# A change to a kernel

A Trainium2 kernel in raw Bass. Each change is traced through the code before it is run; then its result is given, and at the end why.

## The inputs

From the reference program:

~~~python
D_MODEL = 1024
BATCH = 1
SEQ = 2048
DEPTH = 1
CHUNK = 64
N_META = 16
HEAD_DIM = 64
A_HEADS = 8
A_KV_HEADS = 2
A_WINDOW = 128
A_WINDOW_CHUNKS = A_WINDOW // CHUNK
B_HEADS = 8
B_KV_RANK = 128
IDX_HEADS = 8
IDX_DIM = 64
TOPK_MAX = 256
B_Q_BLOCK = 64
D_FF = -(-8 * D_MODEL // (3 * 256)) * 256
DEEPNORM_ALPHA = (2 * DEPTH) ** 0.25
DEEPNORM_BETA = (8 * DEPTH) ** -0.25
A_Q = A_HEADS * HEAD_DIM
A_KV = A_KV_HEADS * HEAD_DIM
B_Q = B_HEADS * HEAD_DIM
IN_COLS = (A_Q, A_KV, A_KV, B_Q, B_KV_RANK, IDX_HEADS * IDX_DIM, IDX_DIM, IDX_HEADS, 2 * D_MODEL)
IN_WIDTH = sum(IN_COLS)
kernel_name = "hybrid_swa_sink_dsa_gated_deepnorm"
_drawn_inputs = setup_inputs
def setup_inputs(seed: int = 0) -> dict:
    key = jax.random.key(seed)
    ks = jax.random.split(key, 24)
    def nrm(k, shape, scale):
        return jax.random.normal(k, shape, jnp.float32) * scale
    beta = DEEPNORM_BETA
    return {
        "x": nrm(ks[0], (BATCH, SEQ, D_MODEL), 1.0),
        "meta_tokens": nrm(ks[1], (N_META, D_MODEL), 1.0),
        "ln0_g": 1.0 + nrm(ks[2], (D_MODEL,), 0.02),
        "ln0_b": nrm(ks[3], (D_MODEL,), 0.02),
        "w_in": nrm(ks[4], (DEPTH, D_MODEL, IN_WIDTH), D_MODEL ** -0.5),
        "b_gate": nrm(ks[5], (DEPTH, 2 * D_MODEL), 0.02),
        "kv_norm_g": 1.0 + nrm(ks[6], (DEPTH, B_KV_RANK), 0.02),
        "w_uk": nrm(ks[7], (DEPTH, B_HEADS, B_KV_RANK, HEAD_DIM), B_KV_RANK ** -0.5),
        "w_uv": nrm(ks[8], (DEPTH, B_HEADS, B_KV_RANK, HEAD_DIM), B_KV_RANK ** -0.5),
        "k_idx_g": 1.0 + nrm(ks[9], (DEPTH, IDX_DIM), 0.02),
        "k_idx_b": nrm(ks[10], (DEPTH, IDX_DIM), 0.02),
        "sinks": nrm(ks[11], (DEPTH, A_HEADS), 0.5),
        "w_o_a": nrm(ks[12], (DEPTH, A_Q, D_MODEL), A_Q ** -0.5 * beta),
        "w_o_b": nrm(ks[13], (DEPTH, B_Q, D_MODEL), B_Q ** -0.5 * beta),
        "w_out": nrm(ks[14], (DEPTH, D_MODEL, D_MODEL), D_MODEL ** -0.5 * beta),
        "ln1_g": 1.0 + nrm(ks[15], (DEPTH, D_MODEL), 0.02),
        "ln1_b": nrm(ks[16], (DEPTH, D_MODEL), 0.02),
        "w_ff_gate": nrm(ks[17], (DEPTH, D_MODEL, D_FF), D_MODEL ** -0.5),
        "w_ff_up": nrm(ks[18], (DEPTH, D_MODEL, D_FF), D_MODEL ** -0.5),
        "w_ff_down": nrm(ks[19], (DEPTH, D_FF, D_MODEL), D_FF ** -0.5 * beta),
        "ln2_g": 1.0 + nrm(ks[20], (DEPTH, D_MODEL), 0.02),
        "ln2_b": nrm(ks[21], (DEPTH, D_MODEL), 0.02),
    }
def setup_inputs(seed=0):
    import zlib
    import numpy as np
    out = dict(_drawn_inputs(seed))
    spreads = {}
    factors = {'meta_tokens': 8.0,
     'b_gate': 8.0,
     'kv_norm_g': 8.0,
     'k_idx_g': 5.134,
     'k_idx_b': 6.364,
     'sinks': 8.0,
     'ln1_g': 2.748,
     'ln1_b': 2.729,
     'ln2_g': 2.953,
     'ln2_b': 2.749}
    for name, (base, spread) in spreads.items():
        noise = np.random.default_rng([zlib.crc32(name.encode()), seed]).standard_normal(out[name].shape)
        drawn = base * np.exp(spread * noise) if base else spread * noise
        out[name] = __import__('jax').numpy.asarray(drawn.astype(out[name].dtype))
    for name, factor in factors.items():
        out[name] = (out[name] * factor).astype(out[name].dtype)
    return out
~~~

## The kernel

This version passes the check below. Parts that the changes do not touch are left out, as marked.

~~~python
from contextlib import ExitStack
import concourse.bass as bass
from concourse import mybir
ALU = mybir.AluOpType
ACT = mybir.ActivationFunctionType
AX = mybir.AxisListType.X
F32 = mybir.dt.float32
F32R = mybir.dt.float32r
I32 = mybir.dt.int32
BF16 = mybir.dt.bfloat16
P = 128
D = 1024
# ... lines 13 to 18 left out
DH = 64
TOPK = 256
DFF = 2816
FT = DFF // P
GROUP = 512
NG = SEQ // GROUP
TPG = GROUP // P
ALPHA = 2.0 ** 0.25
PAD = CHUNK
LP = L + PAD
BIG = 1e37
START = 1
MARK = -3e38
R_QA, R_KA, R_VA, R_QB, R_CB, R_QI, R_KI, R_WI, R_GATE = 0, 512, 640, 768, 1280, 1408, 1920, 1984, 2048
SPLIT_CHUNKS = 16
GATE_COL = 1992
FIRST_CHUNKS, KEY_CHUNKS = [4, 5, 10, 15, 11, 12, 13, 14], 4
# ... lines 36 to 38 left out
MANTISSA = 23
# ... lines 40 to 42 left out
STEPS = TILES * HEADS
# ... lines 44 to 48 left out
FIRST_STEP, LAST_STEP = -IDX_AHEAD - 7, max(HEADS * (2 * LATE - 2) + 10, STEPS - IDX_AHEAD + 1)
RELOAD_STEPS = 3
# ... lines 51 to 57 stand in the diff
    def __init__(self, nc, tag):
        super().__init__()
        self.nc, self.tag, self.all_sems = nc, tag, []
    def sb(self, name, shape, dt=F32):
        return self.enter_context(self.nc.sbuf_tensor(f"{self.tag}_{name}", shape, dt))
    def ps(self, name, shape):
        return self.enter_context(self.nc.psum_tensor(f"{self.tag}_{name}", shape, F32))
    def sem(self, name):
        self.all_sems.append(self.enter_context(self.nc.semaphore(f"{self.tag}_{name}")))
        return self.all_sems[-1]
    def begin(self, sp):
        for sem in self.all_sems:
            sp.sem_inc(sem, START)
    def sems(self, name, n=2):
        return [self.sem(f"{name}{i}") for i in range(n)]
# ... lines 73 to 90 left out
def piece_steps():
    def columns(n):
        m, (t, h), q = n + IDX_AHEAD, divmod(n, HEADS), (n + HEADS) // (2 * HEADS)
        index = width(m // HEADS) + 200 if 0 <= m < STEPS else 0
# ... lines 95 to 125 left out
def project_and_select(nc, x, meta_tokens, ln0_g, ln0_b, w_in, b_gate, kv_norm_g, k_idx_g, k_idx_b, h0, proj, v_nat, h_kept, c_kept, dist_kept, late_score, w_uk, wuk_t):
    c_nat_kept, c_hi_kept, c_lo_kept = c_kept
    with Scope(nc, "pj") as s:
# ... lines 129 to 143 left out
        with Scope(nc, "ln") as a:
# ... lines 145 to 152 left out
            stats = [a.sb(f"stats{u}", [P, 2, 6]) for u in range(2)]
            mean_var = [a.sb(f"mv{u}", [P, 2]) for u in range(2)]
            var_eps = [a.sb(f"ve{u}", [P, 1]) for u in range(2)]
            rstd = [a.sb(f"rstd{u}", [P, 1]) for u in range(2)]
# ... lines 157 to 163 left out
            var_ready, rstd_ready, centered, scaled, h_ready = a.sem("var_ready"), a.sem("rstd_ready"), a.sem("centered"), a.sem("scaled"), a.sem("h_ready")
# ... lines 165 to 185 left out
            with nc.Block() as block:
                @block.sync
                def _(sp):
# ... lines 189 to 199 left out
                    def store_sum(k):
                        g, c = SUMS[k]
                        row, col = FIRST_CHUNKS[c] * P, PAD + first_column(g)
# ... lines 203 to 243 left out
                def _(pool):
# ... lines 245 to 248 left out
                    def inverse_root(i):
                        n, u = TOKENS[i][1], i % 2
                        pool.wait_ge(var_ready, i + 1 + START)
                        pool.tensor_tensor(rstd[u][0:n, :], var_eps[u][0:n, :], half_ln[0:n, :], ALU.pow).then_inc(rstd_ready, 1)
                    def add_shift(i):
                        n = TOKENS[i][1]
                        pool.wait_ge(scaled, i + 1 + START)
                        pool.tensor_tensor(hb[i % 3][0:n, :], hb[i % 3][0:n, :], shift[0:n, :], ALU.add).then_inc(h_ready, 1)
                        pool.drain()
# ... lines 258 to 329 left out
                def _(act):
# ... lines 331 to 333 left out
                    def scale(i):
                        n, u = TOKENS[i][1], i % 2
                        act.wait_ge(centered, i + 1 + START)
                        act.wait_ge(rstd_ready, i + 1 + START)
                        act.activation(hb[i % 3][0:n, :], hb[i % 3][0:n, :], ACT.Copy, scale=rstd[u][0:n, :]).then_inc(scaled, 1)
# ... lines 339 to 370 left out
        with Scope(nc, "se") as a:
            w_hi, w_lo = [first_hi, a.sb("w_hi", [P, KT, P], F32R)], [first_lo, a.sb("w_lo", [P, KT, P], F32R)]
            row = [a.sb(f"row{v}", [P, GROUP]) for v in range(3)]
            bias_rows = a.sb("bias_rows", [SPLIT_CHUNKS, P])
            ki_hi = a.sb("ki_hi", [P, L], F32R)
            kg, bias, stats, mean_var = a.sb("kg", [P, DH]), a.sb("bias", [P, SPLIT_CHUNKS]), a.sb("stats", [P, 6]), a.sb("mv", [P, 2])
            square, var_eps = a.sb("square", [P, 1]), a.sb("ve", [P, 2])
            ki_lo = a.sb("ki_lo", [P, L], F32R)
            kb, rstd, neg_scale, undo = a.sb("kb", [P, DH]), a.sb("rstd", [P, 2]), a.sb("neg_scale", [P, HEADS // 2]), a.sb("undo", [P, 2])
# ... lines 380 to 419 left out
            def search_a(n, half):
                q, at = divmod(n + HEADS, 2 * HEADS)
                return (q + 1, 2 * at - 1 + half) if 0 <= q < LATE - 1 else (None, None)
            def search_b(n, half):
                q, at = divmod(n, 2 * HEADS)
# ... lines 425 to 438 left out
            with nc.Block() as block:
# ... lines 440 to 521 left out
                def _(pool):
# ... lines 523 to 527 left out
                    def low_part(k, quarters=range(4)):
                        for e in quarters:
                            if e == 0:
                                pool.wait_ge(hi_ready, k + 1 + START)
                            of = slice(2 * e, 2 * e + 2)
# ... lines 533 to 540 left out
                    def inverse_root(j):
                        rows = KEY_TILES[j][1]
                        pool.wait_ge(var_ready, j + 1 + START)
                        pool.tensor_tensor(rstd[0:rows, :], var_eps[0:rows, :], half[0:rows, :], ALU.pow).then_inc(rstd_ready, 1)
# ... lines 545 to 565 left out
                    def judge(q, c, r):
# ... lines 567 to 591 left out
                        else:
# ... lines 593 to 595 left out
                            if i < MANTISSA - 1:
                                pool.tensor_tensor(one(cand, c), one(base, c), one(step, c), ALU.add).then_inc(cand_ready[c], 1)
                                pool.drain()
                                after = min(i + 2, MANTISSA - 1)
# ... lines 600 to 660 left out
                def _(pe):
# ... lines 662 to 693 left out
                    def index(m, b):
                        t, h = divmod(m, HEADS)
                        i = idx_at[m, b]
                        a0, wb = cuts(t)[b]
                        if h == 0 and b == 0:
                            pe.wait_ge(qi_lo, t + 1 + START)
                            pe.wait_ge(key_lo, t + 2 + START)
                        if i >= 2:
                            pe.wait_ge(rel_ready, i - 1 + START)
                        for a in range(0, wb, 512):
                            n = min(512, wb - a)
                            cols = slice(a0 + a, a0 + a + n)
                            pe.matmul(big_i[i % 2][:, a:a + n], qi_2[t % 2][:, h, :], ki_hi[:, cols], start=True, stop=False)
                            last = pe.matmul(big_i[i % 2][:, a:a + n], qi_2[t % 2][:, h, :], ki_lo[:, cols], start=False, stop=True)
                        last.then_inc(idx_ready, 1)
# ... lines 709 to 729 left out
                def _(act):
# ... lines 731 to 737 left out
                    def evacuate(u):
# ... lines 739 to 744 left out
                        else:
                            at = chunk - SPLIT_CHUNKS
# ... lines 747 to 804 left out
                    act.activation(w_idx[:, :, :], back[:, 0:TILES * HEADS].rearrange("p (t h) -> p t h", h=HEADS), ACT.Copy,
                                   scale=HEADS ** -0.5 * DH ** -0.5)
# ... lines 807 to 837 left out
                def _(dve):
                    def normalize(j):
                        n = KEY_TILES[j][1]
                        dve.wait_ge(square_ready, j + 1 + START)
                        dve.bn_stats(stats[0:n, :], nat[0:n, 2 * P:2 * P + DH])
                        dve.drain()
                        dve.bn_aggr(mean_var[0:n, :], stats[0:n, :])
                        dve.drain()
                        dve.tensor_scalar(var_eps[0:n, 1:2], mean_var[0:n, 1:2], 1e-5, None, ALU.add)
                        dve.tensor_scalar(var_eps[0:n, 0:1], square[0:n, :], 1.0 / P, 1e-6, ALU.mult, ALU.add)
                        dve.drain()
                        dve.sem_inc(var_ready, 1)
                        dve.wait_ge(rstd_ready, j + 1 + START)
                        if j >= 2:
                            dve.wait_ge(n_stored[j % 2], 16 * (j // 2) + START)
                        if j >= 2:
                            dve.wait_ge(back_ready, j - 1 + START)
                        dve.scalar_tensor_tensor(out=cn[j % 2][0:n, :], in0=nat[0:n, 0:P], scalar=rstd[0:n, 0:1], in1=cg[0:n, :], op0=ALU.mult, op1=ALU.mult)
                        dve.tensor_scalar(kn[j % 2][0:n, 1, :], nat[0:n, 2 * P:2 * P + DH], mean_var[0:n, 0:1], rstd[0:n, 1:2], ALU.subtract, ALU.mult)
                        dve.drain()
                        dve.tensor_tensor(kn[j % 2][0:n, 1, :], kn[j % 2][0:n, 1, :], kg[0:n, :], ALU.mult)
                        dve.drain()
                        dve.tensor_tensor(kn[j % 2][0:n, 0, :], kn[j % 2][0:n, 1, :], kb[0:n, :], ALU.add)
                        dve.drain()
                        dve.tensor_copy(kn[j % 2][0:n, 1, :], kn[j % 2][0:n, 0, :]).then_inc(norm_ready, 1)
# ... lines 863 to 997 left out
                    for n in range(FIRST_STEP, LAST_STEP + 1):
# ... lines 999 to 1008 left out
                        t, at = selected(n)
# ... lines 1010 to 1025 left out
def attention(nc, proj, v_nat, wuk_t, w_uv, sinks, attn, c_kept, dist_kept, score, done_with):
    c_nat_kept, c_hi_kept, c_lo_kept = c_kept
    with Scope(nc, "at") as s:
# ... lines 1029 to 1134 left out
        with nc.Block() as block:
# ... lines 1136 to 1200 left out
            def _(pool):
# ... lines 1202 to 1252 left out
                def judge(q, c, r):
# ... lines 1254 to 1278 left out
                    else:
# ... lines 1280 to 1282 left out
                        if i < MANTISSA - 1:
                            pool.tensor_tensor(one(cand, c), one(base, c), one(step, c), ALU.add).then_inc(cand_ready[c], 1)
                            pool.drain()
                            after = min(i + 2, MANTISSA - 1)
# ... lines 1287 to 1342 left out
            def _(pe):
# ... lines 1344 to 1366 left out
                def window_logits(t, n):
# ... lines 1368 to 1370 left out
                    for h in range(4 * n, 4 * n + 4):
                        r = slice(h % 2 * DH, h % 2 * DH + DH)
                        at = h % 2 * 512 + h // 2 % 2 * 256
# ... lines 1374 to 1480 left out
            def _(act):
# ... lines 1482 to 1484 left out
                def latent_exp(n):
# ... lines 1486 to 1488 left out
                    act.activation(u_b[n % 3][:, 0:width(t)], u_b[n % 3][:, 0:width(t)], ACT.Exp, bias=min_b[:, c, len(blocks(t)) - 1:len(blocks(t))],
                                   scale=-1.0, accum_out=den_b[:, c:c + 1]).then_inc(p_ready, 1)
# ... lines 1491 to 1587 left out
            def _(dve):
# ... lines 1589 to 1741 left out
                dve.sem_inc(const_ready, 1)
# ... lines 1743 to 1761 left out
def mix_and_ffn(nc, proj, attn, h0, h1_turned_d, h1_nat, comb, f_kept, down_comb, w_o_a, w_o_b, w_out, ln1_g, ln1_b, w_gate, w_up, w_down,
                ln2_g, ln2_b, out, outer):
    with Scope(nc, "ff") as s:
        ident = s.sb("ident", [P, P])
        ln = [s.sb(f"ln{n}", [P, D]) for n in range(2)]
        resid_all = s.sb("resid", [P, 2 * TPG, D])
# ... lines 1768 to 1771 left out
        with Scope(nc, "ff_rounded") as r:
            ring = r.sb("ring", [P, RING, 2, GROUP], F32R)
            pairs = [r.sb(f"pair{q}", [P, 2, 4, GROUP], F32R) for q in range(len(PRODUCTS))]
            a_ring = r.sb("a_ring", [P, RING, 2, GROUP], F32R)
        w_o_first = s.sb("w_o", [P, KT // 2, D])
        with Scope(nc, "ff_mixing") as r:
            att = r.sb("att", [P, KT, GROUP])
            beneath = r.sb("beneath", [P, 10 * CELL])
            gates_all, turned_all = r.sb("gates", [P, 4, GROUP]), r.sb("turned", [P, 4, GROUP])
        f_q = [s.sb(f"f_q{u}", [P, FT // 2, GROUP]) for u in range(5)]
# ... lines 1782 to 1787 stand in the diff
        resid = [resid_all[:, TPG * u:TPG * u + TPG, :] for u in range(2)]
        att_hi, att_lo, mix_lo, mix_hi = [both(pairs[1 + u]) for u in range(4)]
        w_all = pairs[5][:, :, :, :].rearrange("p e k c -> p e (k c)")
        w_hi, w_lo = [[w_all[:, e, u * D:u * D + D] for u in range(2)] for e in range(2)]
# ... lines 1792 to 1806 left out
        w_o_loaded = s.sems("w_o_loaded", KT // 2)
        w_loaded, hi_ready, lo_ready, w_used = s.sems("w_loaded"), s.sems("hi_ready"), s.sems("lo_ready"), s.sems("w_used")
        att_loaded, att_hi_ready, att_lo_ready, h0_loaded = s.sems("att_loaded"), s.sem("att_hi_ready"), s.sem("att_lo_ready"), s.sem("h0_loaded")
        gates_loaded, gates_used = s.sems("gates_loaded"), s.sems("gates_used")
        mix_ready, mix_hi_ready, mix_lo_ready = s.sem("mix_ready"), s.sem("mix_hi_ready"), s.sem("mix_lo_ready")
        pair_free = s.sems("pair_free", TPG)
        sums_ready = s.sem("sums_ready")
        var_ready, rstd_ready = s.sem("var_ready"), s.sem("rstd_ready")
        h1_ready, h1_turned, h1_stored, nat_stored = s.sem("h1_ready"), s.sem("h1_turned"), s.sem("h1_stored"), s.sem("nat_stored")
        job_loaded, job_done, job_stored = s.sems("job_loaded"), s.sem("job_done"), s.sems("job_stored")
        h_loaded, h_hi_ready, h_lo_ready = s.sems("h_loaded"), s.sem("h_hi_ready"), s.sem("h_lo_ready")
        raw_loaded, sum_ready, f_hi_ready, f_lo_ready = s.sems("raw_loaded", 3), s.sems("sum_ready"), s.sem("f_hi_ready"), s.sem("f_lo_ready")
        product_ready, snapped, corner_ready, silu_ready, feat_ready = (s.sem("product_ready"), s.sem("snapped"), s.sem("corner_ready"),
                                                                        s.sem("silu_ready"), s.sem("feat_ready"))
        feat_stored = s.sems("feat_stored", 3)
        fsum_ready, fsum_stored = s.sem("fsum_ready"), s.sems("fsum_stored", 4)
# ... lines 1823 to 1828 stand in the diff
        def loaded1(g, c):
            return 16 * (KT // 2 * g + c // 2 + 1)
# ... lines 1831 to 1847 left out
        for a in range(TPG):
            for i, item in enumerate(x for p, x in order if p == a):
                pair_at[item] = (a, i)
# ... lines 1851 to 1856 stand in the diff
        SLOTS = len(f_q)
        H_JOBS = {(0, 1 + k): ("h", 1, k) for k in range(TPG)}
        W_JOBS = {(0, 5 + k): ("w", 0, k) for k in range(5)} | {(1, 1 + k): ("w", 0, 5 + k) for k in range(NI - 5)}
        JOBS = [("h", 0, k) for k in range(TPG)] + list((H_JOBS | W_JOBS).values())
        job_of = H_JOBS | W_JOBS
        LATE_JOBS = TPG + len([at for at in job_of if at[0] == 0])
# ... lines 1863 to 1872 left out
        def d_operand(n, k):
            return f_q[n % SLOTS][:, k, :]
# ... lines 1875 to 1878 left out
                    "S3": comb[p, 2][:, ks, :], "A22": comb[p, 1][:, ks, :], "S4": h1_turned_d[2 * p + 1][:, late, :]}[PRODUCTS[q]]
        def b_source(q, k):
# ... lines 1881 to 1886 stand in the diff
            return d // NI // NQ, d // NI % NQ, d % NI
        with nc.Block() as block:
            @block.sync
            def _(sp):
                s.begin(sp)
                outer.begin(sp)
# ... lines 1893 to 1896 left out
                def load_gates(g, n):
# ... lines 1898 to 1901 left out
                    for b in range(2):
                        row = n * P + R_GATE + b * D
                        sp.dma_start(gates[u][:, b, :], proj[row:row + P, g * GROUP + PAD + META:(g + 1) * GROUP + PAD + META]).then_inc(gates_loaded[u], 16)
# ... lines 1905 to 1954 left out
                def load_raw(j):
                    it, m = divmod(j, 2)
                    if j >= 3:
                        sp.wait_ge(f_lo_ready, f_step((j - 3) // 2, NQ - 1, (j - 3) % 2) + 1 + START)
# ... lines 1959 to 1966 left out
                def store_feature(it, at, c):
                    sp.wait_ge(feat_ready, 4 * it + at + 1 + START)
                    p, k = divmod(it, NI)
                    sp.dma_start(f_kept[p, DOWN.index(("A11", "A22", "A12")[c])][:, k, :], quadrant(it, c)).then_inc(feat_stored[c], 16)
                def store_sum(it, j):
                    sp.wait_ge(fsum_ready, 4 * it + j + 1 + START)
                    p, k = divmod(it, NI)
                    sp.dma_start(f_kept[p, DOWN.index(FSUMS[j])][:, k, :], fsums[:, j, :]).then_inc(fsum_stored[j], 16)
                def load_product(n):
                    if n >= SLOTS:
                        sp.wait_ge(a_lo_ready, (n - SLOTS + 1) * NI + START)
                    sp.dma_start(f_q[n % SLOTS][:, :, :], f_kept[n // NQ, n % NQ]).then_inc(fq_loaded[n % SLOTS], 16)
                def features_kept(its):
                    for c in range(3):
                        sp.wait_ge(feat_stored[c], 16 * its + START)
                    for j in range(4):
                        sp.wait_ge(fsum_stored[j], 16 * its + START)
                def load_b(d):
                    p, q, k = of_step(d)
                    if d >= RING:
                        sp.wait_ge(b_lo_ready, d - RING + 1 + START)
                    else:
                        sp.wait_ge(f_lo_ready, f_step(NPASS * NI - 2, NQ - 1, 1) + 1 + START)
# ... lines 1990 to 1995 stand in the diff
                load_gates(0, 0)
                load_gates(0, 1)
                load_w_o(1)
                for n, v in enumerate((ln1_g, ln1_b)):
                    sp.dma_start(ln[n][:, :], v.to_broadcast([P, D])).then_inc(ln_loaded, 16)
# ... lines 2001 to 2064 left out
                for d in range(D_STEPS):
                    p, q, k = of_step(d)
                    n = NQ * p + q
                    if d + RING < D_STEPS:
                        load_b(d + RING)
                    if d in (1, 2):
                        store_sum(NPASS * NI - 1, 2 * d - 2)
                        store_sum(NPASS * NI - 1, 2 * d - 1)
                    if d == 3:
                        features_kept(NPASS * NI)
                        sp.wait_ge(nat_stored, 16 * NG + START)
# ... lines 2076 to 2087 stand in the diff
                    sp.wait_ge(out_stored[h], 16 * TPG * NPASS + START)
            @block.gpsimd
            def _(pool):
                pool.memset(half[:, :], -0.5)
                make_identity(nc, pool, ident, const_ready)
                pool.drain()
# ... lines 2094 to 2105 left out
                def inverse_root(stage, a):
                    pool.wait_ge(var_ready, TPG * stage + a + 1 + START)
                    pool.tensor_tensor(rstd[:, a:a + 1], var_eps[:, a:a + 1], half[:, :], ALU.pow).then_inc(rstd_ready, 1)
                def combine(i):
# ... lines 2110 to 2120 left out
                    pool.sem_inc(job_done, 1)
                def low_weight(step):
                    it, q, m = split_step(step)
                    pool.wait_ge(f_hi_ready, step + 1 + START)
                    pool.tensor_tensor(ring[:, step % RING, 1, :].rearrange("p (k c) -> p k c", c=P), f_operand(it, q, m),
                                       f32(ring[:, step % RING, 0, :]).rearrange("p (k c) -> p k c", c=P), ALU.subtract).then_inc(f_lo_ready, 1)
# ... lines 2127 to 2132 stand in the diff
                    for n in range(KT):
                        if g and n < TPG:
                            inverse_root(g - 1, n)
# ... lines 2136 to 2147 left out
                for step in range(F_STEPS):
                    it, r = divmod(step, PER_IT)
                    if it == 0 and r in (2, 4, 6, 8):
                        inverse_root(NG - 1, r // 2 - 1)
                    if step + LEAD < F_STEPS:
                        low_weight(step + LEAD)
                    if divmod(it, NI) in job_of and r == 7:
                        combine(JOBS.index(job_of[divmod(it, NI)]))
                for d in range(LEAD):
                    low_b(d)
                for d in range(D_STEPS):
# ... lines 2159 to 2170 stand in the diff
                    if b >= 2 * KT:
                        g, b = g + 1, b - 2 * KT
# ... lines 2173 to 2182 left out
                    else:
                        act.wait_ge(w_loaded[u], loaded1(g, b - KT) + START)
                        act.wait_ge(w_used[u], use1(g, b) + START)
                        act.activation(w_hi[u], raw[u], ACT.Copy).then_inc(hi_ready[u], 1)
                def high_att(g, k):
# ... lines 2188 to 2190 left out
                    act.activation(att_hi[:, k, :], att[:, k, :], ACT.Copy).then_inc(att_hi_ready, 1)
                def high_mix(g, n):
                    act.wait_ge(mix_ready, KT * g + n + 1 + START)
                    act.activation(mix_hi[:, n, :], mixed[n % 2], ACT.Copy).then_inc(mix_hi_ready, 1)
# ... lines 2195 to 2234 left out
                def high_weight(step):
# ... lines 2236 to 2246 left out
                    act.activation(ring[:, step % RING, 0, :].rearrange("p (k c) -> p k c", c=P), f_operand(it, q, m), ACT.Copy).then_inc(f_hi_ready, 1)
                def snapshot(step):
# ... lines 2249 to 2254 left out
                    act.activation(snap[:, 2 * m + (q == 2), :], bank[:, Z + m, :], ACT.Copy).then_inc(snapped, 1)
                def silu(it, nth, c):
                    if c == 0:
                        if it == 1:
                            act.wait_ge(nat_stored, 16 * NG + START)
                        elif it:
                            act.wait_ge(feat_stored[c], 16 * (it - 1) + START)
                            act.wait_ge(fsum_ready, 4 * (it - 1) + START)
                    elif it:
                        if c < 3:
                            act.wait_ge(feat_stored[c], 16 * it + START)
# ... lines 2266 to 2275 left out
                def high_a(d):
                    p, q, k = of_step(d)
                    n = NQ * p + q
                    act.wait_ge(fq_loaded[n % SLOTS], 16 * (n // SLOTS + 1) + START)
                    if d < RING:
                        act.wait_ge(f_lo_ready, F_STEPS + START)
                    else:
                        act.wait_ge(d_used, d - RING + 1 + START)
                    act.activation(a_ring[:, d % RING, 0, :], d_operand(n, k), ACT.Copy).then_inc(a_hi_ready, 1)
                def high_b(d):
                    act.wait_ge(b_loaded[d % RING], 16 * (d // RING + 1) + START)
                    if d < RING:
                        act.wait_ge(product_ready, F_STEPS - RING + d + 1 + START)
# ... lines 2289 to 2296 stand in the diff
                high_block(0, 0)
                for k in range(KT):
                    high_att(0, k)
                    if k == 1:
# ... lines 2301 to 2327 left out
                for step in range(F_STEPS + 2):
# ... lines 2329 to 2346 left out
                    if it == 0 and r == 12:
                        store_h1(NG - 1)
                        for n, v in enumerate((ln2_g, ln2_b)):
                            act.dma_start(ln[n][:, :], v.to_broadcast([P, D])).then_inc(ln_loaded, 16)
                    if i == NI - 1 and p + 1 < NPASS and r >= 3 and r % 2:
                        high_h(2 * NQ * (p + 1) + r - 3)
                        high_h(2 * NQ * (p + 1) + r - 2)
                    if p and i == 0 and p < NPASS and r == 1:
                        high_h(2 * NQ * p + 12)
                        high_h(2 * NQ * p + 13)
                    if F_STEPS - LEAD <= step < F_STEPS:
                        high_b(step - F_STEPS + LEAD)
# ... lines 2359 to 2372 stand in the diff
                def low_att(g, k):
                    dve.wait_ge(att_hi_ready, KT * g + k + 1 + START)
                    dve.tensor_tensor(att_lo[:, k, :], att[:, k, :], f32(att_hi[:, k, :]), ALU.subtract).then_inc(att_lo_ready, 1)
                def mix(g, n):
# ... lines 2377 to 2383 left out
                    dve.sem_inc(gates_used[u], 1)
                    dve.sem_inc(pair_free[pair], 1)
# ... lines 2386 to 2398 left out
                def normalize(stage, tile, a, done):
                    for b in range(2):
                        dve.bn_stats(stats[:, a, b, :], tile[:, a, b * 512:b * 512 + 512])
                    dve.drain()
                    dve.bn_aggr(mean_var[:, a, :], stats[:, a, :, :])
                    dve.drain()
                    dve.tensor_scalar(var_eps[:, a:a + 1], mean_var[:, a, 1:2], 1e-5, None, ALU.add).then_inc(var_ready, 1)
                    dve.scalar_tensor_tensor(out=tile[:, a, :], in0=tile[:, a, :], scalar=mean_var[:, a, 0:1], in1=ln[0][:, :],
                                             op0=ALU.subtract, op1=ALU.mult)
                    dve.drain()
                    dve.wait_ge(rstd_ready, TPG * stage + a + 1 + START)
# ... lines 2410 to 2415 stand in the diff
                    dve.tensor_tensor(hop[q][1][:, 2 * e:2 * e + 2, :], hstage[e], f32(hop[q][0][:, 2 * e:2 * e + 2, :]), ALU.subtract).then_inc(h_lo_ready, 1)
                def weight_sums(it, m):
# ... lines 2418 to 2436 left out
                def corner(it, which, m):
                    q, at = {"11": (1, 0), "22": (3, 0), "12": (6, 1)}[which]
# ... lines 2439 to 2451 left out
                def low_a(d):
                    p, q, k = of_step(d)
                    dve.wait_ge(a_hi_ready, d + 1 + START)
                    dve.tensor_tensor(a_ring[:, d % RING, 1, :], d_operand(NQ * p + q, k), f32(a_ring[:, d % RING, 0, :]), ALU.subtract).then_inc(a_lo_ready, 1)
                def feature_sum(it, j):
# ... lines 2457 to 2459 left out
                    if it:
                        dve.wait_ge(fsum_stored[j], 16 * it + START)
# ... lines 2462 to 2465 left out
                def gather(p, q, a):
                    n = NQ * p + q
                    if a < TPG - 1:
                        dve.wait_ge(d_sums, (TPG - 1) * n + a + 1 + START)
                    else:
# ... lines 2471 to 2477 stand in the diff
                    if first:
                        dve.scalar_tensor_tensor(out=part, in0=part, scalar=ALPHA, in1=src, op0=ALU.mult, op1=ALU.add).then_inc(added, 1)
                    else:
                        dve.tensor_tensor(part, src, part, ALU.add).then_inc(added, 1)
                def combine(i):
# ... lines 2483 to 2492 left out
                    dve.sem_inc(job_done, 1)
# ... lines 2494 to 2564 left out
                for d in range(D_STEPS):
                    p, q, k = of_step(d)
                    n = NQ * p + q
                    for a in range(TPG):
                        if n and k == (a if q else 0):
                            gather(*divmod(n - 1, NQ), a)
                    if d + LEAD < D_STEPS:
                        low_a(d + LEAD)
# ... lines 2573 to 2589 stand in the diff
                    pe.wait_ge(hi_ready[u], use + 1 + START)
                    pe.wait_ge(lo_ready[u], use + 1 + START)
# ... lines 2592 to 2605 left out
                def natural(u, first, last_one, hi, lo, at, order=range(TPG), free=None):
# ... lines 2607 to 2615 left out
                    if last_one:
                        pe.drain()
                        pe.sem_inc(w_used[u], 1)
# ... lines 2619 to 2662 left out
                def down(d):
                    p, q, k = of_step(d)
                    n = NQ * p + q
                    pe.wait_ge(a_lo_ready, d + 1 + START)
                    pe.wait_ge(b_lo_ready, d + 1 + START)
                    if d == 0:
                        pe.wait_ge(silu_ready, 4 * NPASS * NI - 2 + START)
                        pe.wait_ge(feat_ready, 4 * NPASS * NI - 2 + START)
                    if d == NI:
                        pe.wait_ge(corner_ready, 6 * NPASS * NI + START)
# ... lines 2673 to 2675 left out
                    for a in range(TPG):
                        if k == 0 and before >= 0:
                            pe.wait_ge(added, TPG * before + a + 1 + START)
                        at = slice(a * P, a * P + P)
# ... lines 2680 to 2697 left out
def build(nc, x, meta_tokens, ln0_g, ln0_b, w_in, b_gate, kv_norm_g, w_uk, w_uv, k_idx_g, k_idx_b, sinks, w_o_a, w_o_b,
          w_out, ln1_g, ln1_b, w_ff_gate, w_ff_up, w_ff_down, ln2_g, ln2_b, out, phases=4):
    h0 = nc.dram_tensor("h0", (L, D), F32, kind="Internal").ap()
    proj = nc.dram_tensor("proj", (4096, LP), F32, kind="Internal").ap()
    v_nat = nc.dram_tensor("v_nat", (LP, P), F32, kind="Internal").ap()
    attn = nc.dram_tensor("attn", (D, SEQ), F32, kind="Internal").ap()
    h_kept = nc.dram_tensor("h_kept", (2, 2, P, KT * GROUP), F32, kind="Internal").ap()
    c_kept = (nc.dram_tensor("c_nat_kept", (L, P), F32, kind="Internal").ap(), nc.dram_tensor("c_hi_kept", (P, L), F32, kind="Internal").ap(),
              nc.dram_tensor("c_lo_kept", (P, L), F32, kind="Internal").ap())
    dist_kept = nc.dram_tensor("dist_kept", (TILES, P, L), F32, kind="Internal").ap()
    with Scope(nc, "out") as outer:
        outer.sems("stored")
        with Scope(nc, "late") as s:
            late_score = [s.sb("score0", [P, 2, L - 2 * P]), s.sb("score1", [P, 2, L])]
            wuk_t = s.sb("wuk_t", [P, HEADS // 2, P])
            done_with = project_and_select(nc, x, meta_tokens, ln0_g, ln0_b, w_in, b_gate, kv_norm_g, k_idx_g, k_idx_b, h0, proj, v_nat, h_kept, c_kept, dist_kept,
                                          late_score, w_uk, wuk_t)
            if phases > 2:
                attention(nc, proj, v_nat, wuk_t, w_uv, sinks, attn, c_kept, dist_kept, late_score, done_with)
        if phases > 3:
            h1_turned = nc.dram_tensor("h1_turned", (NG, P, KT, GROUP), F32, kind="Internal").ap()
            h1_nat = nc.dram_tensor("h1_nat", (NG, P, TPG * D), F32, kind="Internal").ap()
            comb = nc.dram_tensor("comb", (NPASS, 4, P, 4, GROUP), F32, kind="Internal").ap()
            f_kept = nc.dram_tensor("f_kept", (NPASS, len(PRODUCTS), P, FT // 2, GROUP), F32, kind="Internal").ap()
# ... lines 2722 to 2740 left out
~~~

## The check

Each version is built for the chip and then run in the instruction-level simulator with its race detector on. The run must end, and the outputs must be finite and agree with the reference within bounds. A version can fail by a data race, a semaphore race, a deadlock, NaN or inf, wrong values, a read of memory that it has not written, or a refusal by the build. The simulator fills memory that was never written with NaN and refuses most reads of bytes that still belong to an earlier tile.

## Change 1, to the kernel above

~~~diff
--- before.py
+++ after.py
@@ -51,7 +51,7 @@
 WIDEST, RELS = 976, 3
 PRODUCTS = ["A11", "A12", "S2", "S1", "S3", "A22", "S4"]
 DOWN = ["A11", "A12", "S2", "S1", "S3", "S4", "A22"]
-CELL, NPASS, RING, LEAD, NORM_AT = 4 * GROUP, 2, 4, 3, [2, 4, 6, 8]
+CELL, NPASS, RING, LEAD = 4 * GROUP, 2, 4, 3
 def f32(ap):
     return ap.bitcast(F32)
 class Scope(ExitStack):
@@ -1782,6 +1782,7 @@
         rest = s.sb("rest", [P, 2 * len(PRODUCTS) * CELL - 5 * FT // 2 * GROUP])
         raw_all = s.sb("raw", [P, 3 * KT * 2 * P])
         stats, mean_var = s.sb("stats", [P, TPG, 2, 6]), s.sb("mv", [P, TPG, 2])
+        half_stats = s.sb("half_stats", [P, TPG, 2, 6])
         var_eps, rstd, half = s.sb("ve", [P, TPG]), s.sb("rstd", [P, TPG]), s.sb("half", [P, 1])
         def both(pair):
             return pair[:, :, :, :].rearrange("p e k c -> p (e k) c")
@@ -1823,6 +1824,7 @@
         fq_loaded, b_loaded, resid_loaded = s.sems("fq_loaded", 5), s.sems("b_loaded", RING), s.sems("resid_loaded")
         a_hi_ready, a_lo_ready, b_hi_ready, b_lo_ready = s.sem("a_hi_ready"), s.sem("a_lo_ready"), s.sem("b_hi_ready"), s.sem("b_lo_ready")
         d_used, d_sums, added = s.sem("d_used"), s.sem("d_sums"), s.sem("added")
+        centered2, scaled2, h2_last = s.sem("centered2"), s.sem("scaled2"), s.sem("h2_last")
         h2_ready, out_stored = s.sem("h2_ready"), outer.all_sems
         def use1(g, b):
             return KT * g + b // 2
@@ -1851,6 +1853,10 @@
         FREED = [sum(p == a for p, _ in order) for a in range(TPG)]
         LAST_TURNS = {5 + 2 * a: a for a in range(TPG)}
         NQ, NI = len(PRODUCTS), FT // 2
+        after = NI * (NQ - 1)
+        NORMS = {after + k: (0, 0, a) for a, k in enumerate((1, 4, 8, 12))} | {after + k: (0, 1, a) for a, k in enumerate((16, 20, 24, 28))}
+        NORMS |= {after + NI * NQ + k: (1, 0, a) for a, k in enumerate((1, 4, 6, 8))}
+        HALF_STATS = {after + NI * NQ + k: a for a, k in enumerate((2, 5, 7, 9))}
         PER_IT = 2 * NQ
         F_STEPS, D_STEPS = NPASS * NI * PER_IT, NPASS * NQ * NI
         Z, X, W = 0, 2, 4
@@ -1881,6 +1887,8 @@
             even, odd = w_down[2 * k * P:2 * k * P + P, :], w_down[2 * k * P + P:2 * k * P + 2 * P, :]
             return {"A11": even[:, 0:GROUP], "A12": odd[:, 0:GROUP], "S2": down_comb[3][:, k, :], "S1": down_comb[0][:, k, :], "S3": down_comb[2][:, k, :],
                     "S4": odd[:, GROUP:D], "A22": down_comb[1][:, k, :]}[DOWN[q]]
+        def norm_index(p, h, a):
+            return TPG * (2 * p + h) + (a // 2 if (p, h) == (NPASS - 1, 1) else a)
         def quadrant(it, c):
             return fsums[:, 4, :] if c == 0 and it % 2 else fstage[:, c, :]
         def of_step(d):
@@ -1990,6 +1998,9 @@
                     if d == 0:
                         jobs_stored(len(JOBS))
                     sp.dma_start(b_raw[:, d % RING, :], b_source(q, k)).then_inc(b_loaded[d % RING], 16)
+                def load_resid_tile(a):
+                    sp.wait_ge(out_stored[0], 16 * (a + 1) + START)
+                    sp.dma_start(resid[0][:, a, :], h1_nat[2][:, a * D:a * D + D]).then_inc(resid_loaded[0], 16)
                 def load_resid(p, h):
                     sp.dma_start(resid[h].rearrange("p a d -> p (a d)"), h1_nat[2 * p + h]).then_inc(resid_loaded[h], 16)
                 load_w_o(0)
@@ -2076,12 +2087,9 @@
                         load_resid(0, 0)
                     if n == 1 and k == 2:
                         load_resid(0, 1)
-                    if k == 8 and n + 2 < NPASS * NQ:
-                        load_product(n + 2)
-                    if p == 1 and q == 0 and k == 4:
-                        sp.wait_ge(out_stored[0], 16 * TPG + START)
-                        load_resid(1, 0)
-                    if p == 1 and q == 2 and k == 0:
+                    if NORMS.get(d - 8, (1, 0, 0))[:2] == (0, 0):
+                        load_resid_tile(NORMS[d - 8][2])
+                    if p == 1 and q == 2 and k == 4:
                         sp.wait_ge(out_stored[1], 16 * TPG + START)
                         load_resid(1, 1)
                 for h in range(2):
@@ -2127,6 +2135,9 @@
                 def low_b(d):
                     pool.wait_ge(b_hi_ready, d + 1 + START)
                     pool.tensor_tensor(ring[:, d % RING, 1, :], b_raw[:, d % RING, :], f32(ring[:, d % RING, 0, :]), ALU.subtract).then_inc(b_lo_ready, 1)
+                def add_shift(p, h, a):
+                    pool.wait_ge(scaled2, norm_index(p, h, a) + 1 + START)
+                    pool.tensor_tensor(resid[h][:, a, :], resid[h][:, a, :], ln[1][:, :], ALU.add).then_inc(h2_ready, 1)
                 low_part(0, 0)
                 low_part(0, 1)
                 for g in range(NG):
@@ -2159,12 +2170,18 @@
                     p, q, k = of_step(d)
                     if d + LEAD < D_STEPS:
                         low_b(d + LEAD)
-                    if q == NQ - 1 and k in NORM_AT:
-                        inverse_root(NG + 2 * p, NORM_AT.index(k))
-                    if p and q == 0 and k in NORM_AT:
-                        inverse_root(NG + 2 * p - 1, NORM_AT.index(k))
-                for a in range(TPG):
-                    inverse_root(NG + 2 * NPASS - 1, a)
+                    if d - 1 in NORMS:
+                        at, h, a = NORMS[d - 1]
+                        inverse_root(NG + 2 * at + h, a)
+                    if d - 3 in NORMS:
+                        add_shift(*NORMS[d - 3])
+                last = NG + 2 * NPASS - 1
+                inverse_root(last, 0)
+                inverse_root(last, 1)
+                add_shift(NPASS - 1, 1, 0)
+                inverse_root(last, 2)
+                add_shift(NPASS - 1, 1, 2)
+                inverse_root(last, 3)
             @block.scalar
             def _(act):
                 def high_block(g, b):
@@ -2289,8 +2306,24 @@
                     else:
                         act.wait_ge(d_used, d - RING + 1 + START)
                     act.activation(ring[:, d % RING, 0, :], b_raw[:, d % RING, :], ACT.Copy).then_inc(b_hi_ready, 1)
+                def load_late_product(n):
+                    if n >= SLOTS:
+                        act.wait_ge(a_lo_ready, (n - SLOTS + 1) * NI + START)
+                    its = NI * (1 if n < NQ else NPASS)
+                    for c in range(3):
+                        act.wait_ge(feat_stored[c], 16 * its + START)
+                    for j in range(4):
+                        act.wait_ge(fsum_stored[j], 16 * its + START)
+                    act.dma_start(f_q[n % SLOTS][:, :, :], f_kept[n // NQ, n % NQ]).then_inc(fq_loaded[n % SLOTS], 16)
+                def scale(p, h, a):
+                    act.wait_ge(centered2, norm_index(p, h, a) + 1 + START)
+                    act.wait_ge(rstd_ready, TPG * (NG + 2 * p + h) + a + 1 + START)
+                    act.activation(resid[h][:, a, :], resid[h][:, a, :], ACT.Copy, scale=rstd[:, a:a + 1]).then_inc(scaled2, 1)
                 def store_out(p, h, a):
-                    act.wait_ge(h2_ready, TPG * (2 * p + h) + a + 1 + START)
+                    if (p, h) == (NPASS - 1, 1) and a % 2:
+                        act.wait_ge(h2_last, a // 2 + 1 + START)
+                    else:
+                        act.wait_ge(h2_ready, norm_index(p, h, a) + 1 + START)
                     row = (2 * p + h) * GROUP + a * P
                     act.dma_start(out[0, row:row + P, :], resid[h][:, a, :]).then_inc(out_stored[h], 16)
                 load_att(0)
@@ -2359,14 +2392,21 @@
                         high_a(step - F_STEPS + LEAD)
                 for d in range(D_STEPS):
                     p, q, k = of_step(d)
+                    n = NQ * p + q
                     if d + LEAD < D_STEPS:
                         high_b(d + LEAD)
                         high_a(d + LEAD)
-                    if q == NQ - 1 and k - 2 in NORM_AT:
-                        store_out(p, 0, NORM_AT.index(k - 2))
-                    if p and q == 0 and k - 2 in NORM_AT:
-                        store_out(p - 1, 1, NORM_AT.index(k - 2))
-                for a in range(TPG):
+                    if k == 8 and n + 2 < NPASS * NQ:
+                        load_late_product(n + 2)
+                    if d - 2 in NORMS:
+                        scale(*NORMS[d - 2])
+                    if d - 5 in NORMS:
+                        store_out(*NORMS[d - 5])
+                store_out(NPASS - 1, 0, TPG - 1)
+                scale(NPASS - 1, 1, 0)
+                store_out(NPASS - 1, 1, 0)
+                scale(NPASS - 1, 1, 2)
+                for a in range(1, TPG):
                     store_out(NPASS - 1, 1, a)
             @block.vector
             def _(dve):
@@ -2410,6 +2450,27 @@
                     dve.scalar_tensor_tensor(out=tile[:, a, :], in0=tile[:, a, :], scalar=rstd[:, a:a + 1], in1=ln[1][:, :],
                                              op0=ALU.mult, op1=ALU.add).then_inc(done, 1)
                     dve.drain()
+                def half_statistics(a):
+                    dve.bn_stats(half_stats[:, a, 1, :], resid[1][:, a, 512:1024])
+                def center(p, h, a):
+                    stage, tile, last = NG + 2 * p + h, resid[h], (p, h) == (NPASS - 1, 1)
+                    of = half_stats if last else stats
+                    for b in range(1 if last else 2):
+                        dve.bn_stats(of[:, a, b, :], tile[:, a, b * 512:b * 512 + 512])
+                    dve.drain()
+                    dve.bn_aggr(mean_var[:, a, :], of[:, a, :, :])
+                    dve.drain()
+                    dve.wait_ge(rstd_ready, TPG * (stage - 1) + a + 1 + START)
+                    dve.tensor_scalar(var_eps[:, a:a + 1], mean_var[:, a, 1:2], 1e-5, None, ALU.add).then_inc(var_ready, 1)
+                    dve.scalar_tensor_tensor(out=tile[:, a, :], in0=tile[:, a, :], scalar=mean_var[:, a, 0:1], in1=ln[0][:, :],
+                                             op0=ALU.subtract, op1=ALU.mult)
+                    dve.drain()
+                    if not last or a % 2 == 0:
+                        dve.sem_inc(centered2, 1)
+                def scale_and_shift(a):
+                    dve.wait_ge(rstd_ready, TPG * (NG + 2 * NPASS - 1) + a + 1 + START)
+                    dve.scalar_tensor_tensor(out=resid[1][:, a, :], in0=resid[1][:, a, :], scalar=rstd[:, a:a + 1], in1=ln[1][:, :],
+                                             op0=ALU.mult, op1=ALU.add).then_inc(h2_last, 1)
                 def low_h(piece):
                     q, e = piece // 2 % NQ, piece % 2
                     dve.wait_ge(h_hi_ready, piece + 1 + START)
@@ -2471,7 +2532,7 @@
                         dve.wait_ge(d_used, NI * (n + 1) + START)
                     h, b, first = {0: (0, 0, True), 1: (0, 0, False), 2: (0, 1, True), 3: (1, 1, True), 4: (1, 1, False), 5: (0, 1, False), 6: (1, 0, True)}[q]
                     if first:
-                        dve.wait_ge(resid_loaded[h], 16 * (p + 1) + START)
+                        dve.wait_ge(resid_loaded[h], (16 * (1 + TPG * p) if h == 0 else 16 * (p + 1)) + START)
                     part = resid[h][:, a, b * GROUP:b * GROUP + GROUP]
                     src = bank[:, (0 if q in (0, 2, 4, 6) else TPG) + a, :]
                     dve.drain()
@@ -2573,17 +2634,19 @@
                     if d in (0, 1):
                         feature_sum(NPASS * NI - 1, 2 * d)
                         feature_sum(NPASS * NI - 1, 2 * d + 1)
-                    if k in NORM_AT:
+                    if d in NORMS:
                         dve.drain()
-                    if q == NQ - 1 and k in NORM_AT:
-                        normalize(NG + 2 * p, resid[0], NORM_AT.index(k), h2_ready)
-                    if p and q == 0 and k in NORM_AT:
-                        normalize(NG + 2 * p - 1, resid[1], NORM_AT.index(k), h2_ready)
+                        center(*NORMS[d])
+                    if d in HALF_STATS:
+                        dve.drain()
+                        half_statistics(HALF_STATS[d])
                 for a in range(TPG):
                     gather(NPASS - 1, NQ - 1, a)
-                dve.drain()
-                for a in range(TPG):
-                    normalize(NG + 2 * NPASS - 1, resid[1], a, h2_ready)
+                    dve.drain()
+                    center(NPASS - 1, 1, a)
+                    if a == 2:
+                        scale_and_shift(1)
+                scale_and_shift(3)
             @block.tensor
             def _(pe):
                 def weights(u, use):
~~~

### Trace

1. Hunks in order.
- `NORM_AT` is removed.
- `half_stats` [P,4,2,6] is added, 192 bytes per partition.
- Semaphores `centered2`, `scaled2`, `h2_last` are added.
- `after`, `NORMS`, `HALF_STATS` are step tables.
- `norm_index` maps a tile to a count.
- SP: `load_resid_tile` replaces the whole reload of `resid[0]`. The product loads at k == 8 leave SP. The `resid[1]` reload moves to k == 4.
- Pool: `add_shift` is added, with new loop positions and a new tail.
- ACT: `load_late_product`, `scale`, a new wait in `store_out`, new positions and a new tail.
- DVE: `half_statistics`, `center`, `scale_and_shift`, a new count for `resid_loaded[0]`, and a new tail.

2. Constants. `FT = DFF // P` is 2816 / 128 = 22, so NI = 11. `PRODUCTS` has seven names, so NQ = 7. `D_STEPS` = 2 * 7 * 11 = 154, and d runs 0 to 153. `after` = 11 * 6 = 66.
- (0,0,a): 67, 70, 74, 78.
- (0,1,a): 82, 86, 90, 94.
- (1,0,a), from 143 + k with k = 1, 4, 6, 8: 144, 147, 149, 151.
- `HALF_STATS`: 145, 148, 150, 152.

3. Are tiles complete when centred? Product 5 of pass 0 is the last for h = 0. It is gathered at d = 66 + a, before 67, 70, 74, 78. Product 6 (h = 1) is gathered entirely at d = 77, before 82. In pass 1, gather(1,5,a) falls at 143 + a, before 144, 147, 149, 151. `if d in NORMS: dve.drain()` stands before `center`. For half statistics, columns 512 to 1023 of `resid[1]` are touched by products 3 and 4 only, gathered by step 135. Product 4 is n = 11, gathered at 132 + a; product 3 precedes it. The data is final by 145.

4. Is `resid[0]` reloaded in time? Pool shifts (0,0,a) at 70, 73, 77, 81; ACT stores at 72, 75, 79, 83; SP reloads at 75, 78, 82, 86. The first gather of pass 1 is at d = 88 and waits `16 * (1 + TPG * p)` = 80, which is one whole load plus four tiles. SP at 86 needs ACT at 83, and neither needs DVE at 88. For `resid[1]`, the last store is issued at 99, the reload is at 77 + 22 + 4 = 103 behind a wait for all 64, and first use is gather(1,3,a) at 121. That count is whole.

5. Is the per-tile wait on `out_stored[0]` unambiguous? SP at 75 waits 16 + START, while ACT at 75 issues the second store with the same semaphore. ACT reaches store 1 after high_b(78), whose load SP issued at 74, so nothing holds store 1 behind SP's wait. The Trainium skill's DMA page warns that two DMAs in flight sharing a semaphore can fill each other's count before the earlier one has landed. A full first store is likely long before, but no printed wait orders it. This stays open as a possible semaphore race. Whether the detector treats two stores from one queue as ordered is not shown.

6. `rstd` and `var_eps` reuse. `center` waits for the previous stage's `rstd_ready` of the same tile before overwriting `var_eps`. Pool overwrites `rstd[0]` for (0,1,0) at 83, after its add_shift(0,0,3) at 81, which waited for `scaled2`. The ACT reads are therefore finished.

7. Operands. Pool's ADD has two SBUF inputs and an SBUF output; ACT's Copy has a [P,1] scale in SBUF. Nothing touches PSUM. `load_late_product` on ACT waits for `a_lo_ready` before reusing a slot, and for seven store semaphores before reading `f_kept`. For n = 5 and 6 it waits n - 4 products and 16 * 11 on each store semaphore. That matches pass 0, which closes the read.

8. Pool's last trips. The test is `if d - 3 in NORMS`. Key 144 gives d = 147, 147 gives 150, 149 gives 152, and 151 gives 154. The loop ends at 153, so add_shift(1,0,3) is never met there. Does the tail issue it? The tail is `inverse_root(last, 0)`, `inverse_root(last, 1)`, `add_shift(NPASS - 1, 1, 0)`, `inverse_root(last, 2)`, `add_shift(NPASS - 1, 1, 2)`, `inverse_root(last, 3)`. It does not. The shift of tile 3 of (1,0) is absent. inverse_root(1,0,3) falls at 152 and is issued.

9. ACT's last trips. `scale` at d - 2: 146, 149, 151, 153, all issued. `store_out` at d - 5: 149, 152, then 154 and 156. The tail issues `store_out(NPASS - 1, 0, TPG - 1)` alone, so the store of (1,0,2) is also absent. SP ends with `sp.wait_ge(out_stored[h], 16 * TPG * NPASS + START)`, which is 128 for h = 0; only seven stores, 112, can ever be counted.

10. What does ACT's tail wait for? store_out(1,0,3) has norm_index 4 * 2 + 3 = 11 and waits `h2_ready` >= 12 + START. Pool's loop has given 4 + 4 + 3 = 11. `h2_ready` was formerly raised by DVE's `normalize(..., h2_ready)`, and those calls are removed; the only printed increment now is in `add_shift`. The twelfth would be add_shift(1,1,0). Its norm_index is 12, so it waits `scaled2` >= 13 + START. `scaled2` stands at 12 after scale(1,0,3); the thirteenth is `scale(NPASS - 1, 1, 0)`, which stands behind store_out(1,0,3) on ACT. ACT waits for Pool and Pool waits for ACT.

11. Could DVE's tail break the cycle? It raises `centered2`, `var_ready` and `h2_last`, never `h2_ready` or `scaled2`. center(1,1,2) waits only on the previous stage's `rstd_ready`. scale_and_shift(1) waits for inverse_root(last,1), which precedes Pool's blocked shift, so it passes. scale_and_shift(3) needs inverse_root(last,3), behind the blocked shift, so DVE stops too.

12. Weighing. The cycle of step 10 holds on every schedule, and the missing store of step 9 would leave SP waiting even without it. The shared count on `out_stored[0]` in step 5 comes earlier in the run, but it is only possible and depends on how the detector treats stores of one queue. Wrong values are not reached, because the run does not end. The forecast is a hang at the tail of the last pass.

Verdict before the run: it deadlocks (chance of passing: 3 in 100).

### Result

The version failed with a semaphore race.

~~~text
SemaphoreRace: Activation (I-29316) increments semaphore 100:out_stored0 from 17 to 33 and is not ordered after SP (I-24972)'s wait for it >= 17, which can be met by Activation (I-29287) (incremented it to 17) and also by this update: on hardware the wait may pass after either.
~~~

## Trying a fix

Step 5 found this: SP's wait for 17 can be met by Activation's second store, 17 to 33. Each later tile store of that pass must follow its predecessor's completion; a wait in `store_out` orders all three. Steps 8 and 9 found the missing tail calls, restored too.

~~~diff
--- before.py
+++ after.py
@@ -2176,4 +2176,5 @@
                     if d - 3 in NORMS:
                         add_shift(*NORMS[d - 3])
+                add_shift(NPASS - 1, 0, TPG - 1)
                 last = NG + 2 * NPASS - 1
                 inverse_root(last, 0)
@@ -2325,4 +2326,6 @@
                     else:
                         act.wait_ge(h2_ready, norm_index(p, h, a) + 1 + START)
+                    if (p, h) == (0, 0) and a:
+                        act.wait_ge(out_stored[0], 16 * a + START)
                     row = (2 * p + h) * GROUP + a * P
                     act.dma_start(out[0, row:row + P, :], resid[h][:, a, :]).then_inc(out_stored[h], 16)
@@ -2403,4 +2406,5 @@
                     if d - 5 in NORMS:
                         store_out(*NORMS[d - 5])
+                store_out(NPASS - 1, 0, TPG - 2)
                 store_out(NPASS - 1, 0, TPG - 1)
                 scale(NPASS - 1, 1, 0)
~~~

Stores at 75, 79 and 83 now wait for 17, 33 and 49, so every increment beyond an SP count follows the increments counted. None of these waits needs a later SP step. The tail gives `h2_ready` its twelfth increment before store (1,0,3) and brings `out_stored[0]` to 129. The remaining risks are an unseen order behind the partial feature-store counts in `load_late_product` and the unexercised last tiles. A pass is likely. Chance of passing: 85 in 100.

The patched version passed the check.

The run confirms the ordered stores together with the restored tail calls; neither part was tested alone, and the patched version was not run on a chip. The patch cures the race: ACT waits for each earlier pass-0 store of h = 0 before it issues the next. It gives up having two of those stores in flight, and ACT's later work queues behind the waits. The change otherwise stays whole. The try's "must" is stricter than the rule: a store whose increment is ordered after SP's wait for its predecessor would be safe too.

## Why change 1 failed

An increment that a wait for at least a count did not count is safe when it is ordered after the wait or after the increments that the wait counted. The second store was ordered after neither. The Trainium skill's DMA page says why that matters: the engines of one DMA finish independently, so two stores sharing a semaphore can fill a partial count together.

Before the change SP waited for `16 * TPG`, all four stores, and no further store could supply that count.

By that page a chip could be harmed: the reload may overwrite tile 0 while an engine still reads it for `out`. That was not run.

The trace in hindsight. Step 5 found the exact pair but left it open, saying that a full first store "is likely long before" and that the detector's treatment of one queue "is not shown". Likely timing orders nothing, and the DMA page says that completion is not FIFO per issuing engine. Since the step had found no edge from the wait or the first store's completion to the second store, the race was certain in the code.

Step 12 then called it "only possible" and ranked the tail hang above it, although d = 75 comes long before the tail.

The hang of steps 8 to 11 recounts correctly: add_shift(1,0,3) and store_out(1,0,2) both fall at d = 154, beyond 153. The failing run stopped before reaching it, so the hang itself was never observed. The patched version has both calls in its tails and runs to the end.

To carry over. When one wait for a whole batch of DMAs is split into waits per tile on the same semaphore, check that the next DMA's increment is ordered after each partial wait, or after the increments that it counts. If both DMAs can be in flight, the count does not identify which one landed.
